# A change to a kernel

A Trainium2 kernel in raw Bass. Each change is traced through the code before it is run; then its result is given, and at the end why.

## The inputs

From the reference program:

~~~python
D_MODEL = 1024
BATCH = 1
SEQ = 256
DEPTH = 1
GRID_W = 64
SSM_HEADS = 16
SSM_HEAD_DIM = 64
SSM_INNER = SSM_HEADS * SSM_HEAD_DIM
SSM_GROUPS = 2
SSM_STATE = 128
SSM_CONV = 5
SSM_CHUNK = 128
CONV_CH = SSM_INNER + 2 * SSM_GROUPS * SSM_STATE
ATTN_HEADS = 8
ATTN_KV_HEADS = 2
ATTN_HEAD_DIM = 128
ATTN_Q_WIDTH = ATTN_HEADS * ATTN_HEAD_DIM
ATTN_KV_WIDTH = ATTN_KV_HEADS * ATTN_HEAD_DIM
ATTN_Q_BLOCK = 128
ROPE_THETA = 10000.0
ROPE_AXIS_DIM = ATTN_HEAD_DIM // 2
N_BRANCHES = 2
Z_END = SSM_INNER
XBC_END = Z_END + CONV_CH
DTF_END = XBC_END + SSM_HEADS
DTB_END = DTF_END + SSM_HEADS
Q_END = DTB_END + ATTN_Q_WIDTH
K_END = Q_END + ATTN_KV_WIDTH
V_END = K_END + ATTN_KV_WIDTH
IN_COLS = V_END + N_BRANCHES * D_MODEL
SPLITS = [Z_END, XBC_END, DTF_END, DTB_END, Q_END, K_END, V_END]
N_EXPERTS = 32
TOP_K = 4
D_EXPERT = D_MODEL
SWIGLU_LIMIT = 7.0
SWIGLU_ALPHA = 1.702
MOE_BLOCK = 128
NORM_EPS = 1e-6
kernel_name = "hybrid_ssd_axial_gqa_moe_encoder"
~~~

The reference program's inputs, by name, type and shape:

~~~text
x: float32 [1, 256, 1024]
g_mix: float32 [1, 1024]
w_in: float32 [1, 1024, 6176]
conv_w: float32 [1, 5, 1536]
conv_b: float32 [1, 1536]
dt_bias_f: float32 [1, 16]
dt_bias_b: float32 [1, 16]
a_log_f: float32 [1, 16]
a_log_b: float32 [1, 16]
d_skip: float32 [1, 16]
g_ssm: float32 [1, 1024]
q_norm_g: float32 [1, 128]
k_norm_g: float32 [1, 128]
w_br_ssm: float32 [1, 1024, 1024]
w_br_attn: float32 [1, 1024, 1024]
w_out: float32 [1, 1024, 1024]
g_ffn: float32 [1, 1024]
w_router: float32 [1, 1024, 32]
b_router: float32 [1, 32]
w_mlp1: float32 [1, 32, 1024, 2048]
b_mlp1: float32 [1, 32, 2048]
w_mlp2: float32 [1, 32, 1024, 1024]
b_mlp2: float32 [1, 32, 1024]
g_final: float32 [1024]
~~~

## The kernel

This version passes the check below. Parts that the changes do not touch are left out, as marked.

~~~python
import math
import concourse.bass as bass
from concourse import mybir
from contextlib import ExitStack
F32 = mybir.dt.float32
I32 = mybir.dt.int32
ALU = mybir.AluOpType
ACT = mybir.ActivationFunctionType
AXX = mybir.AxisListType.X
P = 128
D = 1024
SEQ = 256
TT = SEQ // P
KD = D // P
# ... lines 15 to 19 left out
XBC_TILES = (D + 2 * 2 * NST) // P
# ... lines 21 to 23 left out
XBC0 = D
# ... lines 25 to 27 left out
NE = 32
TOPK = 4
DE = D
LIMIT = 7.0
WARM = 4
ALPHA = 1.702
EPS = 1e-6
CAP = 64
NPASS = SEQ // CAP
# ... lines 37 to 40 left out
UNIT = KD * UW
RING_MIX = 10
SUMS = 4
RING = 16
PAIRS = RING // 2
# ... lines 46 to 52 stand in the diff
U_XBC, U_Z, U_K, U_Q, U_V, U_G, U_BA, U_BS, U_O = 0, 6, 10, 11, 15, 16, 24, 28, 32
N_MIX = 36
R_GMIX, R_GSSM, R_GFFN, R_CB, R_CW = 0, 8, 16, 24, 36
N_ROWS = R_CW + CONV * XBC_TILES
C_ID, C_ONE, C_LE = (P * i for i in range(3))
C_FIRST = 2 * P
C_IOTA = 3 * P
C_GE, C_NEGF, C_ZERO, C_NEGB = (C_IOTA + CAP + P * i for i in range(4))
# ... lines 61 to 64 left out
def shape_constants():
# ... lines 66 to 74 left out
    c[:, C_IOTA:C_IOTA + CAP] = np.arange(1, CAP + 1)[None, :]
# ... lines 76 to 87 left out
def encoder_layer(nc, x, g_mix, w_in, conv_w, conv_b, dt_bias_f, dt_bias_b, a_log_f, a_log_b, d_skip,
                  g_ssm, q_norm_g, k_norm_g, w_br_ssm, w_br_attn, w_out, g_ffn, w_router, b_router,
                  w_mlp1, b_mlp1, w_mlp2, b_mlp2, g_final, consts, out):
    with ExitStack() as ctx:
# ... lines 92 to 103 left out
        def sem(name):
            return ctx.enter_context(nc.semaphore(name))
        bank = [ctx.enter_context(nc.psum_tensor(f"bank{i}", [P, 512], F32)) for i in range(8)]
        ring = sb("ring", [P, RING, UNIT])
# ... lines 108 to 133 left out
        mix_only = sb("mix_only", [P, UNIT], at=place_of["cst"] + 4 * C_GE)
# ... lines 135 to 143 left out
        arena = sb("arena", [P, 10000])
# ... lines 145 to 157 left out
        slotW = arena[:, 0:512].rearrange("p (b t s) -> p b t s", b=2, t=TT)
        x32 = arena[:, 512:1024].rearrange("p (k s) -> p k s", k=KD)
        ga = arena[:, 1024:1536]
        ub = arena[:, 1536:2048]
        act32 = ub.rearrange("p (k s) -> p k s", k=KD)
        wT = arena[0:NE, 9536:9792]
        gfin = arena[:, 2048:3072]
        b2s = arena[0:NE, 2048:3072]
        grow = arena[NE:NE + 1, 2048:3072]
        sg = arena[:, 3072:3584]
        wide = arena[:, 3584:5632]
# ... lines 169 to 174 stand in the diff
                18: hT[:, :, :].rearrange("p k l -> p (k l)"), 19: xres[:, :, :].rearrange("p t d -> p (t d)")}
        lg36 = arena[:, 6912:6984].rearrange("p (t e) -> p t e", t=TT)
        lgt = lg36[:, :, 0:NE]
        left36 = arena[:, 6984:7056].rearrange("p (t e) -> p t e", t=TT)
        top8 = arena[:, 7056:7072].rearrange("p (t e) -> p t e", t=TT)
# ... lines 180 to 182 left out
        slot0 = slotW[:, 1, :, 0:CAP]
        m_leb = sb("m_leb", [P, P], BF16, at=place_of["arena"] + 4 * 9360)
        onesb = sb("onesb", [P, P], BF16, at=place_of["arena"] + 4 * 9424)
        msk = sb("msk", [P, TT, NE], BF16, at=place_of["arena"] + 4 * 9488)
        ssq = sb("ssq", [P, TT, 4], at=place_of["arena"] + 4 * 9520)
        hb1 = sb("hb1", [P, TT, D], BF16, at=place_of["arena"] + 4 * 7184)
        hb2 = sb("hb2", [P, TT, D], BF16, at=place_of["arena"] + 4 * (7184 + 1024))
        hb = (hb1, hb2, hb3)
        slotP = sb("slotP", [P, 2, TT, CAP], BF16, at=place_of["arena"] + 4 * (7184 + 2048))
# ... lines 192 to 195 left out
        ident = cst[:, C_ID:C_ID + P]
# ... lines 197 to 199 left out
        iota = cst[:, C_IOTA:C_IOTA + CAP]
        slot_full = [sem(f"slot_full{i}") for i in range(RING_MIX)]
        pair_full = [sem(f"pair_full{i}") for i in range(PAIRS)]
        half_full = [sem(f"half_full{h}") for h in range(2)]
# ... lines 204 to 235 left out
        w_ready = sem("w_ready"); wT_psum = sem("wT_psum"); wT_ready = sem("wT_ready")
        route_ready = sem("route_ready")
        p_ready = sem("p_ready"); x_psum = sem("x_psum"); x32_ready = sem("x32_ready")
        left_done = sem("left_done"); right_done = sem("right_done")
        left_h = sem("left_h"); right_h = sem("right_h")
# ... lines 241 to 247 stand in the diff
        over_wT = sem("over_wT"); over_step = sem("over_step"); over_left = sem("over_left")
        fsq_ready = sem("fsq_ready"); fr_ready = sem("fr_ready"); fin_ready = [sem(f"fin_ready{q}") for q in range(4)]
        def mix_slot(n):
            return n % RING_MIX
        def turn(g, first):
            return g - 2 if g >= PAIRS or not first else g
        def pair_at(g, first=False):
            return PAIR_ORDER[turn(g, first) % PAIRS]
        def unit_at(u, first=False):
            if first and u in AWAY:
                return AWAY[u]
            return ring[:, 2 * pair_at(u // 2, first) + u % 2, :]
        def mix_full(eng, n):
            eng.wait_ge(slot_full[mix_slot(n)], 16 * (n // RING_MIX + 1))
        def moe_full(eng, i, u):
            g = u // 2
            eng.wait_ge(pair_full[pair_at(g)], 16 * (turn(g, False) // PAIRS + 1) + i * (16 * BODY * EXP_PAIRS // PAIRS))
        def first_full(eng, u):
# ... lines 266 to 268 left out
            elif g in HALVED and u % 2 == 1:
                eng.wait_ge(half_full[HALVED.index(g)], 16)
            else:
                eng.wait_ge(pair_full[pair_at(g, True)], 16 * (turn(g, True) // PAIRS + 1))
        def unit_used(eng, i, u):
            eng.wait_ge(left_done, i * (BODY * EXP_UNITS) + (u + 1))
            eng.wait_ge(right_done, i * (BODY * EXP_UNITS) + (u + 1))
# ... lines 276 to 293 left out
                return cols(w_br_ssm[0], (n - U_BS) * UW)
            return cols(w_out[0], (n - U_O) * UW)
        w1v = w_mlp1[0].rearrange("e (a p j) n -> e a p (j n)", p=P, j=2)
        w2v = w_mlp2[0].rearrange("e (a p j) n -> e a p (j n)", p=P, j=4)
        def pair_src(e, r):
# ... lines 299 to 304 stand in the diff
            return w_mlp2[0].rearrange("e (a p h j) n -> e a h p (j n)", p=P, h=2, j=2)[e, r - KD // 2, h]
        def pair_dst(p):
            return ring[:, 2 * p:2 * p + 2, :].rearrange("p s n -> p (s n)")
        def k_view(s):
            return ring[:, s, :].rearrange("p (k n) -> p k n", k=KD)
# ... lines 310 to 328 left out
        def _(sp):
            def load_moe(i, g):
                p = pair_at(g)
                sp.dma_start(pair_dst(p), pair_src(i * BODY + g // EXP_PAIRS, g % EXP_PAIRS)).then_inc(pair_full[p], 16)
# ... lines 333 to 354 left out
            def load_first(g):
                p = pair_at(g, True)
                sp.dma_start(pair_dst(p), pair_src(g // EXP_PAIRS, g % EXP_PAIRS)).then_inc(pair_full[p], 16)
            def load_away(u):
                g = u // 2
                sp.dma_start(AWAY[u], half_src(g // EXP_PAIRS, g % EXP_PAIRS, u % 2)).then_inc(away_full, 16)
            sp.wait_ge(y_psum, KD)
            load_away(16)
            for g in range(PAIRS):
                first_free(pair_at(g, True))
# ... lines 365 to 369 left out
            for g in HALVED:
                p = pair_at(g, True)
                for h, done in ((0, pair_full[p]), (1, half_full[HALVED.index(g)])):
                    unit_used(sp, 0, 2 * (turn(g, True) - PAIRS) + h)
                    sp.dma_start(ring[:, 2 * p + h, :], half_src(g // EXP_PAIRS, g % EXP_PAIRS, h)).then_inc(done, 16)
            for g in range(HALVED[-1] + 1, BODY * EXP_PAIRS):
                t = turn(g, True) - PAIRS
                unit_used(sp, 0, 2 * (t + (2 if t >= PAIRS else 0)) + 1)
                load_first(g)
                if t == KD // 2 - 1:
                    sp.wait_ge(rows_done, 1)
                    sp.wait_ge(hb_ready, 1)
                    sp.wait_ge(res_ready, 1)
                    sp.wait_ge(away_full, 16 * 3)
                    load_away(19)
            with sp.Fori(1, NE // BODY - 1) as i:
                for g in range(BODY * EXP_PAIRS):
                    unit_used(sp, i, 2 * (g - PAIRS) + 1)
# ... lines 388 to 400 stand in the diff
                with sp.Fori(0, NE) as e:
                    for r in range(NPASS - 1):
                        sp.wait_ge(over_left, e * (NPASS - 1) + (r + 1))
                        sp.wait_ge(over_y, e * (NPASS - 1) + (r + 1))
                        for q in range(KD // 2):
                            sp.dma_start(pair_dst(q), pair_src(e, q)).then_inc(over_full, 16)
                        sp.wait_ge(over_h, e * (NPASS - 1) + (r + 1))
                        for q in range(2):
                            sp.dma_start(pair_dst(q), pair_src(e, KD // 2 + q)).then_inc(over_full, 16)
# ... lines 410 to 415 left out
        def _(pe):
# ... lines 417 to 420 left out
            for t in range(TT):
                pe.wait_ge(x_in[t], 16)
                for k in range(KD):
                    last = nc.tensor.transpose(bank[2 + k // 2][:, (k % 2) * 256 + t * P:(k % 2) * 256 + (t + 1) * P],
                                               xres[:, t, k * P:(k + 1) * P], ident)
# ... lines 426 to 429 left out
            nc.tensor.transpose(bank[6][:, 0:N_ROWS], prm[0:N_ROWS, :], ident[0:N_ROWS, 0:N_ROWS])
            for j in range(2):
                nc.tensor.transpose(bank[6][:, R_GFFN:R_GFFN + KD].rearrange("p (a j) -> p j a", j=2)[:, j, :], gfr[:, j, :], ident[0:4, 0:4])
            nc.tensor.transpose(bank[6][:, N_ROWS:N_ROWS + 8], dske[:, :], ident[0:8, 0:8]).then_inc(prm_ready, 1)
            pe.wait_ge(xr_ready, 1)
            for t in range(TT):
                last = nc.tensor.matmul(bank[7][:, t * P:(t + 1) * P], stat[:, t:t + 1].to_broadcast([P, P]), ident, start=True, stop=True)
# ... lines 437 to 639 left out
            def rows_in_sums(q, h):
                o = slice(h * 256, (h + 1) * 256)
                return nc.tensor.matmul(bank[SUMS + q][:, o], ident, fin(xres, q)[:, o], start=(h == 0), stop=False, skip_group_check=True)
# ... lines 643 to 654 left out
            def first_gather(k0, k1, b):
                for k in range(k0, k1):
                    for t in range(TT):
                        last = nc.tensor.matmul(bank[b][:, (k - k0) * CAP:(k - k0 + 1) * CAP], xres[:, t, (k // 2) * UW + k % 2:(k // 2 + 1) * UW:2],
                                                slot0[:, t, :], start=(t == 0), stop=(t == TT - 1))
                return last
            def gather(par, b):
                for k in range(KD):
                    for t in range(TT):
                        for part in (2, 1, 0):
                            last = nc.tensor.matmul(bank[b][:, k * CAP:(k + 1) * CAP], hb[part][:, t, k * P:(k + 1) * P],
# ... lines 666 to 674 stand in the diff
                return nc.tensor.matmul(bank[SUMS + q][:, :], wT_[rows, (q // 2) * P:(q // 2 + 1) * P],
                                        ysb[rows, :], start=False, stop=stop, skip_group_check=True)
# ... lines 677 to 692 stand in the diff
                w = unit_at(u, body0)
# ... lines 694 to 724 stand in the diff
                    last = nc.tensor.transpose(bank[3][0:NE, t * P:(t + 1) * P], wtok[:, t, 0:NE], ident)
                last.then_inc(wT_psum, 1)
            def bias_products(t):
                pe.wait_ge(wT_ready, 1)
                for hf in range(2):
# ... lines 730 to 735 left out
            def first_expert():
                pe.wait_ge(pw_ready, 1)
                for q in range(KD):
                    if q in (0, 2):
                        pe.wait_ge(x0_ready, 1 + q // 2)
                    if q == 2:
# ... lines 742 to 748 stand in the diff
                pe.wait_ge(hs_ready, 2)
                transposes(1).then_inc(t_psum, 1)
                pe.wait_ge(route_ready, 1)
                rows_in_sums(3, 0)
                rows_in_sums(3, 1).then_inc(rows_done, 1)
                pe.wait_ge(hb_ready, 3)
# ... lines 755 to 776 stand in the diff
                    if bias_too and q in (3, 5):
# ... lines 778 to 785 stand in the diff
                pe.wait_ge(ys_ready, e)
                for q in range(4):
# ... lines 788 to 797 stand in the diff
            first_expert()
            for c in range(1, BODY):
                expert(0, c, body0=True)
# ... lines 801 to 810 stand in the diff
            again = pe.value_load(over_i[0:1, 0:1], min_val=0, max_val=1)
            with pe.If(again > 0):
                nc.tensor.transpose(bank[3][:, 0:P], ident, ident).then_inc(over_left, 1)
                nc.tensor.transpose(bank[3][:, 0:P], ident, ident).then_inc(over_y, 1)
                with pe.Fori(0, NE) as e:
                    for r in range(NPASS - 1):
                        n = e * (NPASS - 1) + (r + 1)
                        pe.wait_ge(over_place, n)
                        gather(0, 3)
                        slot_transposes(0, 2).then_inc(over_x, 1)
                        pe.wait_ge(over_xr, n)
                        pe.wait_ge(over_full, n * (16 * EXP_PAIRS) - 16 * 2)
                        for k in range(KD):
                            cols_k = ring[:, k, :].rearrange("p (b a c i) -> p b a i c", b=2, a=2, i=4)
                            for m in range(16):
                                o = (m % KD) * CAP
                                last = nc.tensor.matmul(bank[m // 8][:, o:o + CAP],
                                                        cols_k[:, m // KD, m % 2, (m % KD) // 2, :], x32[:, k, :],
# ... lines 829 to 833 left out
                        pe.wait_ge(over_full, n * (16 * EXP_PAIRS))
                        for side in range(2):
                            for k in range(KD):
                                a, i = k // 4, k % 4
                                o = (i % 2) * D + side * 512
                                last = half_product(2, side, act32[:, 2 * i + a, :], ring[:, 2 * a + i // 2, o:o + 512],
                                                    k == 0, k == KD - 1)
                            if side == 0:
# ... lines 842 to 844 left out
                        for q in range(4):
                            last = combine(q, stop=True)
                        last.then_inc(over_c, 1)
        @block.scalar
        def _(act):
# ... lines 850 to 860 left out
            for b in range(2):
                act.wait_ge(xT_psum, 3 + b)
                nc.scalar.activation(hT[:, 4 + 2 * b:6 + 2 * b, :], bank[4 + b][:, :].rearrange("p (k l) -> p k l", k=2),
                                     ACT.Copy).then_inc(xT_high, 1)
            act.wait_ge(prm_ready, 1)
            nc.scalar.activation(prmT[:, :], bank[6][:, 0:N_ROWS + 8], ACT.Copy).then_inc(prm_taken, 1)
            act.dma_start(b1raw, b_mlp1[0]).then_inc(b1_in, 16)
            act.dma_start(wdt[:, :, :], w_in[0].rearrange("(k p) n -> p k n", p=P)[:, :, DT0:DT0 + 2 * NH]).then_inc(wdt_in, 16)
            at = 0
            for v in (dt_bias_f, dt_bias_b, a_log_f, a_log_b, b_router, k_norm_g, q_norm_g):
                act.dma_start(vec[:, at:at + v.shape[1]], v[0].partition_broadcast(P)).then_inc(vec_in, 16)
# ... lines 872 to 875 left out
            def b1_copy():
                act.wait_ge(prm_ready, 2)
                nc.scalar.activation(b1T[:, :, :], bank[7][:, :].rearrange("p (m e) -> p e m", m=16), ACT.Copy).then_inc(prm_taken, 1)
# ... lines 879 to 881 left out
            for u in range(6):
# ... lines 883 to 887 left out
                nc.scalar.activation(xp[:, u % 2, :, PAD:PAD + SEQ], bank[(U_XBC + u) % 2][:, :].rearrange("p (m l) -> p m l", m=2),
                                     ACT.Copy).then_inc(unit_taken, 1)
# ... lines 890 to 898 left out
            for b in range(4):
                act.wait_ge(xN_psum, b + 1)
                t = b // 2
                nc.scalar.activation(hN[:, t, (b % 2) * 512:(b % 2 + 1) * 512], bank[2 + b][:, :], ACT.Copy).then_inc(xN_ready, 1)
            for g in range(2):
                act.wait_ge(cb_psum, g + 1)
                nc.scalar.activation(cb[:, g, :, :], bank[6 + g][:, :].rearrange("p (i l) -> p i l", i=TT), ACT.Copy).then_inc(cb_ready, 1)
            act.wait_ge(dt_in, 1)
            act.wait_ge(vec_in, 16 * 7)
            nc.scalar.activation(dtu[:, :, :], dta[:, :, :], ACT.Exp, scale=-1.0).then_inc(dt_exp, 1)
            nc.scalar.activation(alog_b, alog_b, ACT.Exp).then_inc(dt_exp, 1)
            def qk_square(v, n):
                act.wait_ge(unit_done, n + 1)
                nc.scalar.activation(qk[:, :, v * 256:(v + 1) * 256], bank[n % 2][:, :].rearrange("p (t c) -> p t c", t=TT),
                                     ACT.Copy).then_inc(unit_taken, 1)
                act.wait_ge(unit_taken, n + 1)
                nc.scalar.activation(roped[:, :, v * 256:(v + 1) * 256], qk[:, :, v * 256:(v + 1) * 256], ACT.Square).then_inc(qsq_ready, 1)
            def qT_copy(v):
                act.wait_ge(qT_psum, v + 1)
                dst = kT if v == 0 else qT[:, 2 * v - 2:2 * v, :]
                nc.scalar.activation(dst, bank[2 + v % 4][:, :].rearrange("p (h l) -> p h l", h=2), ACT.Copy).then_inc(qT_ready, 1)
# ... lines 920 to 922 left out
            nc.scalar.activation(acsT[:, :], bank[7][0:96, 256:512], ACT.Copy).then_inc(acsT_ready, 1)
# ... lines 924 to 928 left out
            nc.scalar.activation(vN[:, :, :], bank[U_V % 2][:, :].rearrange("p (t c) -> p t c", t=TT), ACT.Copy).then_inc(unit_taken, 1)
# ... lines 930 to 945 left out
            for g in range(8):
                act.wait_ge(unit_done, U_G + g + 1)
                nc.scalar.activation(sig[:, 2 * g:2 * g + 2, :], bank[(U_G + g) % 2][:, :].rearrange("p (m l) -> p m l", m=2),
                                     ACT.Tanh, scale=0.5).then_inc(unit_taken, 1)
# ... lines 950 to 952 left out
                nc.scalar.activation(probT[:, :, :], bank[5][:, :].rearrange("p (i q) -> p i q", i=TT), ACT.Copy).then_inc(probT_ready, 1)
# ... lines 954 to 957 left out
                nc.scalar.activation(qT[:, g, :], bank[6][:, 0:256], ACT.Copy).then_inc(o_ready, 1)
# ... lines 959 to 962 left out
                nc.scalar.activation(xbcT[:, g, :], xbcT[:, g, :], ACT.Copy, scale=prmT[:, R_GSSM + g:R_GSSM + g + 1]).then_inc(yg_ready, 1)
            act.wait_ge(ssq_psum, 1)
            nc.scalar.activation(stat[:, 34:36], bank[7][:, 256:288].rearrange("p (t a) -> p a t", t=TT)[:, 0, :],
                                 ACT.Copy, bias=EPS, scale=1.0 / D).then_inc(ssq_ready, 1)
            act.wait_ge(rB_psum, 1)
            nc.scalar.activation(rB, bank[7][:, 256:512], ACT.Copy).then_inc(rB_ready, 1)
# ... lines 969 to 974 left out
            nc.scalar.activation(x1T[:, KD - 1, :], bank[0][:, 0:256], ACT.Copy,
                                 scale=prmT[:, R_GFFN + KD - 1:R_GFFN + KD]).then_inc(x1T_last, 1)
            act.wait_ge(x1r_ready, 1)
            for t in range(TT):
                last = nc.scalar.activation(in_row_order(hb1[:, t, :]), by_row_pairs(xres[:, t, :]), ACT.Copy, scale=stat[:, 20 + t:21 + t])
            last.then_inc(hb_ready, 1)
# ... lines 981 to 984 left out
            act.wait_ge(res_ready, 1)
            nc.scalar.activation(hb2[:, :, :], wide, ACT.Copy).then_inc(hb_ready, 1)
            act.wait_ge(res_ready, 2)
            nc.scalar.activation(hb3[:, :, :], wide, ACT.Copy).then_inc(hb_ready, 1)
            act.wait_ge(hb_ready, 3)
# ... lines 990 to 996 stand in the diff
                    nc.scalar.activation(wT[:, :], bank[3][0:NE, 0:SEQ], ACT.Copy).then_inc(wT_ready, 1)
# ... lines 998 to 1026 stand in the diff
                with act.Fori(0, NE) as e:
                    for r in range(NPASS - 1):
                        n = e * (NPASS - 1) + (r + 1)
                        act.wait_ge(over_x, n)
                        nc.scalar.activation(slotWT, bank[2][:, 0:256], ACT.Copy).then_inc(over_wT, 1)
                        act.wait_ge(over_ga, n)
                        nc.scalar.activation(sg, ga, ACT.Sigmoid, scale=ALPHA).then_inc(over_sg, 1)
                        act.wait_ge(over_left, n + 1)
                        act.wait_ge(over_y, n + 1)
                        nc.scalar.activation(ysb, bank[2][:, :], ACT.Copy).then_inc(over_ys, 1)
                        act.wait_ge(over_c, n)
            for q in range(4):
                act.wait_ge(c_psum, q + 1)
                nc.scalar.activation(wide[:, q * 512:(q + 1) * 512], bank[SUMS + q][:, :], ACT.Square, accum_out=stat[:, 28 + q:29 + q]).then_inc(fsq_ready, 1)
            for t in range(TT):
# ... lines 1042 to 1044 left out
                nc.scalar.activation(fin(hN, q), fin(hN, q), ACT.Copy, scale=stat[:, 36 + t:37 + t]).then_inc(fin_ready[q], 1)
        @block.gpsimd
        def _(pool):
# ... lines 1048 to 1053 left out
            def rsqrt_mean(o, n, count):
                link(nc.gpsimd.tensor_scalar(stat[:, o:o + n], stat[:, o:o + n], 1.0 / count, EPS, ALU.mult, ALU.add))
                return nc.gpsimd.tensor_tensor(stat[:, o:o + n], stat[:, o:o + n], stat[:, 40:40 + n], ALU.pow)
            pool.wait_ge(xsq_ready, 2)
            rsqrt_mean(0, TT, D).then_inc(xr_ready, 1)
# ... lines 1059 to 1061 left out
            for g in range(8):
                pool.wait_ge(ysq_ready, g + 1)
                nc.gpsimd.tensor_tensor(sqacc, sqacc, sqb, ALU.add).then_inc(ysq_added, 1)
# ... lines 1065 to 1068 left out
            rsqrt_mean(20, TT, D).then_inc(x1r_ready, 1)
# ... lines 1070 to 1075 left out
        def _(dve):
# ... lines 1077 to 1080 left out
            V.tensor_copy(dske[:, :].rearrange("j (h p) -> j h p", h=2),
                          dskr[:, :].unsqueeze(2).to_broadcast([8, 2, HD])).then_inc(dsk_ready, 1)
# ... lines 1083 to 1095 left out
            V.tensor_tensor(sel[:, :], sel[:, :], cst[0:96, C_ID + 64:C_ID + 96], ALU.add).then_inc(sel_ready, 1)
# ... lines 1097 to 1128 left out
            def rope(v):
# ... lines 1130 to 1134 left out
                V.tensor_reduce(ss, new, AXX, ALU.add).then_inc(qr_ready, 1)
# ... lines 1136 to 1149 left out
                V.tensor_tensor(new, new, tmp, ALU.add).then_inc(roped_ready, 1)
# ... lines 1151 to 1162 left out
            def seg_mask(g):
                for hh in range(2):
# ... lines 1165 to 1172 left out
                    V.scalar_tensor_tensor(e[:, 512:768], b[:, 256:512], b1, cst[:, C_ZERO:C_ZERO + 256], ALU.add, ALU.add).then_inc(seg_masked, 1)
# ... lines 1174 to 1204 left out
            for g in range(8):
# ... lines 1206 to 1209 left out
                V.scalar_tensor_tensor(xbcT[:, g, :], xbcT[:, g, :], prmT[:, N_ROWS + g:N_ROWS + g + 1], bank[7][:, 0:256],
                                       ALU.mult, ALU.add).then_inc(yz_ready, 1)
# ... lines 1212 to 1217 left out
            for u in range(4):
                n = U_BA + u
                dve.wait_ge(unit_done, n + 1)
                V.scalar_tensor_tensor(hT[:, 2 * u:2 * u + 2, :], sig[:, KD + 2 * u:KD + 2 * u + 2, :], 1.0,
                                       bank[n % 2][:, :].rearrange("p (m l) -> p m l", m=2), ALU.add, ALU.mult).then_inc(unit_taken, 1)
# ... lines 1223 to 1229 left out
            for u in range(4):
# ... lines 1231 to 1236 left out
                V.tensor_tensor(hT[:, 2 * u:2 * u + 2, :], hT[:, 2 * u:2 * u + 2, :], s, ALU.add).then_inc(mix_ready, 1)
# ... lines 1238 to 1243 left out
            V.memset(slotWT, 0.0).then_inc(pw_ready, 1)
# ... lines 1245 to 1247 left out
            for u in range(4):
# ... lines 1249 to 1251 left out
                V.scalar_tensor_tensor(x_, bank[n % 2][:, :].rearrange("p (t c) -> p t c", t=TT), 0.5, x_,
                                       ALU.mult, ALU.add).then_inc(unit_taken, 1)
# ... lines 1254 to 1256 left out
            V.tensor_reduce(stat[:, 20:22], ssq[:, :, :], AXX, ALU.add).then_inc(x1sum_ready, 1)
# ... lines 1258 to 1280 left out
            last.then_inc(p_ready, 1)
# ... lines 1282 to 1291 left out
            def first_residual(t):
                dve.wait_ge(hb_ready, 1)
# ... lines 1294 to 1302 left out
            first_residual(1).then_inc(res_ready, 1)
            dve.wait_ge(x_psum, 1)
            first_tokens(4, KD, 3).then_inc(x32_ready, 1)
            link(V.tensor_reduce(cnt[:, 0:1], bank[7][:, 2 * NE:3 * NE], AXX, ALU.max))
            link(V.tensor_scalar(cnt[:, 1:2], cnt[:, 0:1], float(CAP), None, ALU.is_gt))
            V.tensor_copy(over_i[:, :], cnt[:, 1:2]).then_inc(route_ready, 1)
            dve.wait_ge(w_ready, 1)
            for t in range(TT):
                for hf in range(2):
                    V.tensor_scalar(slotW[:, 0, t, hf * CAP:(hf + 1) * CAP], iota, rankm[:, t, 0:1], wtok[:, t, 0:1],
                                    ALU.is_equal, ALU.mult)
            dve.wait_ge(hb_ready, 2)
            dve.wait_ge(res_ready, 1)
            V.tensor_tensor(hs3, hs3, hb2[:, :, :], ALU.subtract).then_inc(res_ready, 1)
            def place(e, c, shift=0):
                for t in range(TT):
                    rk = rankm[:, t, bass.ds(e, 1)]
                    wk = wtok[:, t, bass.ds(e, 1)]
                    if shift:
                        link2(V.tensor_scalar(shifted[:, t:t + 1], rk, -float(shift), None, ALU.add))
                        rk = shifted[:, t:t + 1]
                    V.tensor_scalar(slotP[:, c % 2, t, :], iota, rk, None, ALU.is_equal)
                    V.tensor_scalar(slotW[:, c % 2, t, 0:CAP], iota, rk, wk, ALU.is_equal, ALU.mult)
                    last = V.tensor_scalar(slotW[:, c % 2, t, CAP:P], iota, rk, wk, ALU.is_equal, ALU.mult)
                return last
# ... lines 1328 to 1334 stand in the diff
                g_, u_, s_ = side(ga), side(ub), side(sg)
# ... lines 1336 to 1342 stand in the diff
                dve.wait_ge(ga_ready, 2 * e + (h + 1))
                step(V.scalar_tensor_tensor(u_, u_, 1.0, g_, ALU.add, ALU.mult))
                dve.wait_ge(sg_ready, 2 * e + (h + 1))
                V.tensor_tensor(u_, u_, s_, ALU.mult).then_inc(actT_ready, 1)
            def gate_up(step, e, ga_sem):
                bias = b1T[:, bass.ds(e, 1), :].rearrange("p a m -> p (a m)")
                V.tensor_tensor(ga.rearrange("p (m s) -> p m s", m=KD), bank[0][:, :].rearrange("p (m s) -> p m s", m=KD),
                                bias[:, 0:KD].unsqueeze(2).to_broadcast([P, KD, CAP]), ALU.add)
                step(V.tensor_tensor(ub.rearrange("p (m s) -> p m s", m=KD), bank[1][:, :].rearrange("p (m s) -> p m s", m=KD),
                                     bias[:, KD:2 * KD].unsqueeze(2).to_broadcast([P, KD, CAP]), ALU.add))
                V.tensor_scalar(ga, ga, LIMIT, None, ALU.min).then_inc(ga_sem, 1)
                step(V.tensor_scalar(ub, ub, LIMIT, -LIMIT, ALU.min, ALU.max))
                step(V.scalar_tensor_tensor(ub, ub, 1.0, ga, ALU.add, ALU.mult))
            def expert(i, c, final):
                e = i * BODY + c
                step = chain(dve, moe_dve_step, e * LINKS)
                if not final:
# ... lines 1360 to 1366 stand in the diff
                assert step.count[0] == LINKS
            LINKS = 2 * 4
            with dve.Fori(0, NE // BODY - 1) as i:
                for c in range(BODY):
                    expert(i, c, False)
# ... lines 1372 to 1377 stand in the diff
            with dve.If(again > 0):
                with dve.Fori(0, NE) as e:
                    for r in range(NPASS - 1):
                        n = e * (NPASS - 1) + (r + 1)
                        link2 = chain(dve, over_step, e * (OSTEPS * (NPASS - 1)) + r * OSTEPS)
                        place(e, 0, (r + 1) * CAP).then_inc(over_place, 1)
# ... lines 1384 to 1388 left out
                        V.tensor_tensor(ub, ub, sg, ALU.mult).then_inc(over_act, 1)
# ... lines 1390 to 1392 left out
            for t in range(TT):
                dve.wait_ge(c_psum, 2 * t + 2)
# ... lines 1395 to 1399 left out
_INS = ["x", "g_mix", "w_in", "conv_w", "conv_b", "dt_bias_f", "dt_bias_b", "a_log_f", "a_log_b", "d_skip",
        "g_ssm", "q_norm_g", "k_norm_g", "w_br_ssm", "w_br_attn", "w_out", "g_ffn", "w_router", "b_router",
        "w_mlp1", "b_mlp1", "w_mlp2", "b_mlp2", "g_final"]
_OUT = ((1, SEQ, D), "float32")
# ... lines 1404 to 1421 left out
~~~

## The check

Each version is built for the chip and then run in the instruction-level simulator with its race detector on. The run must end, and the outputs must be finite and agree with the reference within bounds. A version can fail by a data race, a semaphore race, a deadlock, NaN or inf, wrong values, a read of memory that it has not written, or a refusal by the build. The simulator fills memory that was never written with NaN and refuses most reads of bytes that still belong to an earlier tile.

## Change 1, to the kernel above

~~~diff
--- before.py
+++ after.py
@@ -46,7 +46,6 @@
 PAIR_ORDER = (7, 3, 4, 0, 6, 5, 1, 2)
 EXP_UNITS = 12
 EXP_PAIRS = EXP_UNITS // 2
-SPLIT_PAIRS = (KD // 2 - 1, EXP_PAIRS - 1)
 HALVED = (PAIRS + 2, PAIRS + 3)
 BODY = 4
 BF16 = mybir.dt.bfloat16
@@ -169,6 +168,8 @@
         hb3 = sb("hb3", [P, TT, D], BF16, at=place_of["arena"] + 4 * 3584)
         hs = arena[:, 4608:5632]
         ysb = arena[:, 5632:6144]
+        ub_last = arena[:, 6144:6656]
+        act32_last = ub_last.rearrange("p (k s) -> p k s", k=KD)
         slotWT = arena[:, 6656:6912]
         lastWT = arena[:, 9536:9792]
         AWAY = {16: mix_only[:, :], 17: hN[:, :, :].rearrange("p t d -> p (t d)"),
@@ -241,7 +242,7 @@
         ga_ready = sem("ga_ready"); sg_ready = sem("sg_ready"); actT_ready = sem("actT_ready")
         hs_ready = sem("hs_ready"); t_psum = sem("t_psum")
         pw_psum = sem("pw_psum"); pw_ready = sem("pw_ready")
-        hb_ready = sem("hb_ready"); res_ready = sem("res_ready"); ys_ready = sem("ys_ready"); c_psum = sem("c_psum")
+        hb_ready = sem("hb_ready"); res_ready = sem("res_ready"); ys_ready = sem("ys_ready"); ysr_ready = sem("ysr_ready"); c_psum = sem("c_psum")
         over_full = sem("over_full"); over_place = sem("over_place"); over_x = sem("over_x"); over_xr = sem("over_xr")
         over_h = sem("over_h"); over_ga = sem("over_ga"); over_sg = sem("over_sg"); over_act = sem("over_act")
         over_y = sem("over_y"); over_ys = sem("over_ys"); over_c = sem("over_c")
@@ -299,6 +300,16 @@
             if r < KD // 2:
                 return w1v[bass.ds(e, 1), r, :, :].rearrange("a p n -> (a p) n")
             return w2v[bass.ds(e, 1), r - KD // 2, :, :].rearrange("a p n -> (a p) n")
+        def row_src(e, r, h, j):
+            return w_mlp2[0].rearrange("e (a p h j) n -> e a h j p n", p=P, h=2, j=2)[e, r - KD // 2, h, j]
+        def last_src(g):
+            up, down = KD // 2, EXP_PAIRS - KD // 2
+            if g < 2 * EXP_PAIRS:
+                return NE - BODY + g // EXP_PAIRS, g % EXP_PAIRS
+            g -= 2 * EXP_PAIRS
+            if g < 2 * up:
+                return NE - 2 + g // up, g % up
+            return NE - 2 + (g - 2 * up) // down, up + (g - 2 * up) % down
         def half_src(e, r, h):
             if r < KD // 2:
                 return w_mlp1[0].rearrange("e (a p j) n -> e a j p n", p=P, j=2)[e, r, h]
@@ -388,13 +399,14 @@
                     load_moe(i, g)
             for g in range(BODY * EXP_PAIRS):
                 unit_used(sp, NE // BODY - 1, 2 * (g - PAIRS) + 1)
-                r = g - (BODY - 1) * EXP_PAIRS
-                if r in SPLIT_PAIRS:
-                    p = pair_at(g)
-                    sp.dma_start(ring[:, 2 * p, :], half_src(NE - 1, r, 0)).then_inc(pair_full[p], 16)
-                    sp.dma_start(ring[:, 2 * p + 1, :], half_src(NE - 1, r, 1)).then_inc(half_full[SPLIT_PAIRS.index(r)], 16)
+                p = pair_at(g)
+                e, r = last_src(g)
+                if g == BODY * EXP_PAIRS - 1:
+                    sp.dma_start(ring[:, 2 * p, :], half_src(e, r, 0)).then_inc(pair_full[p], 16)
+                    for j in range(2):
+                        sp.dma_start(ring[:, 2 * p + 1, j * D:(j + 1) * D], row_src(e, r, 1, j)).then_inc(half_full[j], 16)
                 else:
-                    load_moe(NE // BODY - 1, g)
+                    sp.dma_start(pair_dst(p), pair_src(e, r)).then_inc(pair_full[p], 16)
             sp.wait_ge(route_ready, 1)
             again = sp.value_load(over_i[0:1, 0:1], min_val=0, max_val=1)
             with sp.If(again > 0):
@@ -666,9 +678,9 @@
                                                     slotP[:, par, t, :], start=(t == 0 and part == 2),
                                                     stop=(t == TT - 1 and part == 0))
                 return last
-            def slot_transposes(par, b):
+            def slot_transposes(par, b, at=0):
                 for t in range(TT):
-                    last = nc.tensor.transpose(bank[b][:, t * P:(t + 1) * P], slotW[:, par, t, :], ident)
+                    last = nc.tensor.transpose(bank[b][:, at + t * P:at + (t + 1) * P], slotW[:, par, t, :], ident)
                 return last
             def combine(q, stop=False, wT_=slotWT):
                 rows = slice((q % 2) * CAP, (q % 2 + 1) * CAP)
@@ -677,16 +689,8 @@
             def half_product(b, side, tokens, w, start, stop):
                 return nc.tensor.matmul(bank[b][side * CAP:(side + 1) * CAP, :], tokens, w,
                                         start=start, stop=stop, skip_group_check=True)
-            def last_full(q):
-                if q // 2 in SPLIT_PAIRS and q % 2 == 1:
-                    pe.wait_ge(half_full[SPLIT_PAIRS.index(q // 2)], 16 * 2)
-                else:
-                    moe_full(pe, NE // BODY - 1, (BODY - 1) * EXP_UNITS + q)
-            def up_unit(i, c, q, final=False, body0=False):
-                u = c * EXP_UNITS + q
-                if final:
-                    last_full(q)
-                elif body0:
+            def up_unit(i, u, q, up=0, body0=False):
+                if body0:
                     first_full(pe, u)
                 else:
                     moe_full(pe, i, u)
@@ -694,31 +698,29 @@
                 for b in range(2):
                     for side, half_done, unit_half in ((0, left_h, left_done), (1, right_h, right_done)):
                         n = 2 * b + side
-                        mm = half_product(b, side, x32[:, q, :], w[:, n * 512:(n + 1) * 512], q == 0, q == KD - 1)
+                        mm = half_product(up + b, side, x32[:, q, :], w[:, n * 512:(n + 1) * 512], q == 0, q == KD - 1)
                         if b == 0 and q == KD - 1:
                             mm.then_inc(half_done, 1)
                         if b == 1:
                             mm.then_inc(unit_half, 1)
-            def down_unit(i, c, q, final=False, body0=False):
-                u = c * EXP_UNITS + q
-                j = q - KD
-                if final:
-                    last_full(q)
-                elif body0:
+            def down_unit(i, u, j, to=2, act_=act32, rows_apart=False, body0=False):
+                if body0:
                     first_full(pe, u)
-                else:
+                elif not rows_apart:
                     moe_full(pe, i, u)
                 w = unit_at(u, body0)
                 for ii in range(2):
+                    if rows_apart:
+                        pe.wait_ge(half_full[ii], 16 * 2)
                     for side, unit_half in ((0, left_done), (1, right_done)):
                         o = ii * D + side * 512
-                        mm = half_product(2, side, act32[:, 2 * (2 * (j % 2) + ii) + j // 2, :], w[:, o:o + 512],
+                        mm = half_product(to, side, act_[:, 2 * (2 * (j % 2) + ii) + j // 2, :], w[:, o:o + 512],
                                           j == 0 and ii == 0, j == 3 and ii == 1)
                         if ii == 1:
                             mm.then_inc(unit_half, 1)
-            def transposes(b):
+            def transposes(b, up=0):
                 for j in range(4):
-                    last = nc.tensor.transpose(bank[b][:, j * P:(j + 1) * P], hs[:, b * 512 + j * P:b * 512 + (j + 1) * P], ident)
+                    last = nc.tensor.transpose(bank[up + b][:, j * P:(j + 1) * P], hs[:, b * 512 + j * P:b * 512 + (j + 1) * P], ident)
                 return last
             def weights_T():
                 for t in range(TT):
@@ -742,7 +744,7 @@
                         first_gather(4, KD, 3).then_inc(x_psum, 1)
                     if q == 4:
                         pe.wait_ge(x32_ready, 1)
-                    up_unit(0, 0, q, body0=True)
+                    up_unit(0, q, q, body0=True)
                 rows_in_sums(2, 1)
                 pe.wait_ge(hs_ready, 1)
                 transposes(0).then_inc(t_psum, 1)
@@ -755,22 +757,21 @@
                 pe.wait_ge(p_ready, 2)
                 gather(1, 3).then_inc(x_psum, 1)
                 down_units(0, 0, body0=True)
-            def down_units(i, c, final=False, body0=False):
+            def down_units(i, c, body0=False):
                 e = i * BODY + c
-                for q in range(KD, EXP_UNITS):
-                    if q == KD:
+                for j in range(4):
+                    if j == 0:
                         pe.wait_ge(actT_ready, 2 * e + 1)
-                    elif q == KD + 2:
+                    elif j == 2:
                         pe.wait_ge(actT_ready, 2 * e + 2)
-                        if not final:
-                            slot_transposes(c % 2, 1).then_inc(pw_psum, 1)
-                    down_unit(i, c, q, final, body0)
-            def expert(i, c, final=False, body0=False, bias_too=False, gain_too=False):
+                        slot_transposes(c % 2, 1).then_inc(pw_psum, 1)
+                    down_unit(i, c * EXP_UNITS + KD + j, j, body0=body0)
+            def expert(i, c, body0=False, bias_too=False, gain_too=False):
                 e = i * BODY + c
                 pe.wait_ge(pw_ready, e + 1)
                 pe.wait_ge(x32_ready, e + 1)
                 for q in range(KD):
-                    up_unit(i, c, q, final, body0)
+                    up_unit(i, c * EXP_UNITS + q, q, body0=body0)
                     if bias_too and q == 1:
                         pe.wait_ge(late_in, 16 * 3)
                         weights_T()
@@ -778,8 +779,6 @@
                         bias_products(q // 4)
                     if gain_too and q in (1, 3):
                         gain_rows(q // 2)
-                    if final and q == 5:
-                        slot_transposes(c % 2, 3).then_inc(pw_psum, 1)
                 for b in range(2):
                     pe.wait_ge(hs_ready, 2 * e + (b + 1))
                     transposes(b).then_inc(t_psum, 1)
@@ -788,10 +787,47 @@
                     combine(q)
                 if gain_too:
                     pe.wait_ge(gfin_ready, 2)
-                if not final:
-                    pe.wait_ge(p_ready, e + 2)
-                    gather((c + 1) % 2, 3).then_inc(x_psum, 1)
-                down_units(i, c, final, body0)
+                pe.wait_ge(p_ready, e + 2)
+                gather((c + 1) % 2, 3).then_inc(x_psum, 1)
+                down_units(i, c, body0)
+            def last_two():
+                i, e = NE // BODY - 1, NE - 2
+                u0 = (BODY - 2) * EXP_UNITS
+                pe.wait_ge(pw_ready, e + 1)
+                pe.wait_ge(x32_ready, e + 1)
+                for q in range(KD):
+                    up_unit(i, u0 + q, q)
+                for b in range(2):
+                    pe.wait_ge(hs_ready, 2 * e + (b + 1))
+                    transposes(b).then_inc(t_psum, 1)
+                pe.wait_ge(ys_ready, e)
+                for q in range(4):
+                    combine(q)
+                pe.wait_ge(p_ready, e + 2)
+                gather((e + 1) % 2, 3).then_inc(x_psum, 1)
+                pe.wait_ge(x32_ready, e + 2)
+                for q in range(KD):
+                    up_unit(i, u0 + KD + q, q, up=2)
+                    if q == 2:
+                        pe.wait_ge(actT_ready, 2 * e + 2)
+                        slot_transposes(e % 2, 1).then_inc(pw_psum, 1)
+                        slot_transposes((e + 1) % 2, 1, at=256).then_inc(pw_psum, 1)
+                for b in range(2):
+                    pe.wait_ge(hs_ready, 2 * (e + 1) + (b + 1))
+                    transposes(b, up=2).then_inc(t_psum, 1)
+                for j in range(4):
+                    down_unit(i, u0 + 2 * KD + j, j, to=0)
+                pe.wait_ge(pw_ready, NE + 1)
+                for j in range(4):
+                    if j == 0:
+                        pe.wait_ge(actT_ready, 2 * NE - 1)
+                    elif j == 2:
+                        pe.wait_ge(actT_ready, 2 * NE)
+                    down_unit(i, u0 + 2 * KD + 4 + j, j, to=1, act_=act32_last, rows_apart=(j == 3))
+                    if j == 0:
+                        pe.wait_ge(ys_ready, NE - 1)
+                        for q in range(4):
+                            combine(q)
             pe.wait_ge(p_ready, 1)
             first_gather(0, 2, 3).then_inc(x0_psum, 1)
             first_gather(2, 4, 2).then_inc(x0_psum, 1)
@@ -801,10 +837,11 @@
             with pe.Fori(1, NE // BODY - 1) as i:
                 for c in range(BODY):
                     expert(i, c)
-            for c in range(BODY):
-                expert(NE // BODY - 1, c, final=(c == BODY - 1), bias_too=(c == 0), gain_too=(c == 1))
+            for c in range(BODY - 2):
+                expert(NE // BODY - 1, c, bias_too=(c == 0), gain_too=(c == 1))
+            last_two()
             pe.wait_ge(ys_ready, NE)
-            pe.wait_ge(pw_ready, NE + 1)
+            pe.wait_ge(ysr_ready, 1)
             for q in range(4):
                 combine(q, stop=True, wT_=lastWT).then_inc(c_psum, 1)
             pe.wait_ge(route_ready, 1)
@@ -990,7 +1027,21 @@
             nc.scalar.activation(stat[:, 24:25], stat[:, 40:41], ACT.Sigmoid)
             act.dma_start(b2s, b_mlp2[0]).then_inc(late_in, 16)
             act.dma_start(grow, g_final).then_inc(late_in, 16)
-            def expert(i, c, final=False, bias_too=False, gain_too=False):
+            def hidden_copies(i, e, u, up=0):
+                act.wait_ge(left_h, e + 1)
+                act.wait_ge(right_h, e + 1)
+                nc.scalar.activation(hs[:, 0:512].rearrange("q (i p) -> q i p", i=4),
+                                     bank[up][:, :].rearrange("q (p i) -> q i p", i=4), ACT.Copy).then_inc(hs_ready, 1)
+                unit_used(act, i, u)
+                nc.scalar.activation(hs[:, 512:1024].rearrange("q (i p) -> q i p", i=4),
+                                     bank[up + 1][:, :].rearrange("q (p i) -> q i p", i=4), ACT.Copy).then_inc(hs_ready, 1)
+            def gate_sigmoids(e):
+                for h in range(2):
+                    act.wait_ge(ga_ready, 2 * e + (h + 1))
+                    nc.scalar.activation(sg.rearrange("p (i a s) -> p i a s", i=4, a=2)[:, :, h, :],
+                                         ga.rearrange("p (i a s) -> p i a s", i=4, a=2)[:, :, h, :], ACT.Sigmoid,
+                                         scale=ALPHA).then_inc(sg_ready, 1)
+            def expert(i, c, bias_too=False, gain_too=False):
                 e = i * BODY + c
                 if bias_too:
                     act.wait_ge(wT_psum, 1)
@@ -998,29 +1049,32 @@
                 for h in range(2 if gain_too else 0):
                     act.wait_ge(gain_psum, h + 1)
                     nc.scalar.activation(gfin[:, h * 512:(h + 1) * 512], bank[3][:, :], ACT.Copy, scale=float(D) ** 0.5).then_inc(gfin_ready, 1)
-                def slot_copy():
-                    act.wait_ge(pw_psum, e + 1)
-                    nc.scalar.activation(lastWT if final else slotWT, bank[3 if final else 1][:, 0:256], ACT.Copy).then_inc(pw_ready, 1)
-                act.wait_ge(left_h, e + 1)
-                act.wait_ge(right_h, e + 1)
-                nc.scalar.activation(hs[:, 0:512].rearrange("q (i p) -> q i p", i=4),
-                                     bank[0][:, :].rearrange("q (p i) -> q i p", i=4), ACT.Copy).then_inc(hs_ready, 1)
-                unit_used(act, i, c * EXP_UNITS + KD - 1)
-                nc.scalar.activation(hs[:, 512:1024].rearrange("q (i p) -> q i p", i=4),
-                                     bank[1][:, :].rearrange("q (p i) -> q i p", i=4), ACT.Copy).then_inc(hs_ready, 1)
-                for h in range(2):
-                    act.wait_ge(ga_ready, 2 * e + (h + 1))
-                    nc.scalar.activation(sg.rearrange("p (i a s) -> p i a s", i=4, a=2)[:, :, h, :],
-                                         ga.rearrange("p (i a s) -> p i a s", i=4, a=2)[:, :, h, :], ACT.Sigmoid,
-                                         scale=ALPHA).then_inc(sg_ready, 1)
-                slot_copy()
+                hidden_copies(i, e, c * EXP_UNITS + KD - 1)
+                gate_sigmoids(e)
+                act.wait_ge(pw_psum, e + 1)
+                nc.scalar.activation(slotWT, bank[1][:, 0:256], ACT.Copy).then_inc(pw_ready, 1)
                 unit_used(act, i, c * EXP_UNITS + EXP_UNITS - 1)
                 nc.scalar.activation(ysb, bank[2][:, :], ACT.Copy).then_inc(ys_ready, 1)
+            def last_two():
+                i, e = NE // BODY - 1, NE - 2
+                u0 = (BODY - 2) * EXP_UNITS
+                hidden_copies(i, e, u0 + KD - 1)
+                gate_sigmoids(e)
+                act.wait_ge(pw_psum, e + 2)
+                nc.scalar.activation(slotWT, bank[1][:, 0:256], ACT.Copy).then_inc(pw_ready, 1)
+                nc.scalar.activation(lastWT, bank[1][:, 256:512], ACT.Copy).then_inc(pw_ready, 1)
+                hidden_copies(i, e + 1, u0 + 2 * KD - 1, up=2)
+                gate_sigmoids(e + 1)
+                unit_used(act, i, u0 + 2 * KD + 3)
+                nc.scalar.activation(ysb, bank[0][:, :], ACT.Copy).then_inc(ys_ready, 1)
+                unit_used(act, i, BODY * EXP_UNITS - 1)
+                nc.scalar.activation(ysb[:, 0:256], bank[1][:, 0:256], ACT.Copy).then_inc(ys_ready, 1)
             with act.Fori(0, NE // BODY - 1) as i:
                 for c in range(BODY):
                     expert(i, c)
-            for c in range(BODY):
-                expert(NE // BODY - 1, c, final=(c == BODY - 1), bias_too=(c == 0), gain_too=(c == 1))
+            for c in range(BODY - 2):
+                expert(NE // BODY - 1, c, bias_too=(c == 0), gain_too=(c == 1))
+            last_two()
             act.wait_ge(route_ready, 1)
             again = act.value_load(over_i[0:1, 0:1], min_val=0, max_val=1)
             with act.If(again > 0):
@@ -1328,7 +1382,7 @@
             def tokens_in(b):
                 return V.tensor_tensor(x32, bank[b][:, :].rearrange("p (k s) -> p k s", k=KD),
                                        prmT[:, R_GFFN:R_GFFN + KD].unsqueeze(2).to_broadcast([P, KD, CAP]), ALU.mult)
-            def activations(step, e, h):
+            def activations(step, e, h, up=0, ub=ub):
                 bias = b1T[:, bass.ds(e, 1), :].rearrange("p a m -> p (a m)")
                 def side(x):
                     return x.rearrange("p (i a s) -> p i a s", i=4, a=2)[:, :, h, :]
@@ -1336,7 +1390,7 @@
                 for o, b in ((g_, 0), (u_, 1)):
                     bias_h = bias[:, b * KD:(b + 1) * KD].rearrange("p (i a) -> p i a", a=2)[:, :, h:h + 1]
                     dve.wait_ge(t_psum, 2 * e + (b + 1))
-                    step(V.tensor_tensor(o, side(bank[b][:, :]), bias_h.to_broadcast([P, 4, CAP]), ALU.add))
+                    step(V.tensor_tensor(o, side(bank[up + b][:, :]), bias_h.to_broadcast([P, 4, CAP]), ALU.add))
                     if b == 0:
                         V.tensor_scalar(g_, g_, LIMIT, None, ALU.min).then_inc(ga_ready, 1)
                 step(V.tensor_scalar(u_, u_, LIMIT, -LIMIT, ALU.min, ALU.max))
@@ -1360,7 +1414,7 @@
                     dve.wait_ge(pw_ready, e + 1)
                     place(e + 1, c + 1).then_inc(p_ready, 1)
                 for h in range(2):
-                    activations(step, e, h)
+                    activations(step, e, h, *((2, ub_last) if final else ()))
                 if not final:
                     dve.wait_ge(x_psum, e + 2)
                     tokens_in(3).then_inc(x32_ready, 1)
@@ -1372,6 +1426,8 @@
             for c in range(BODY - 1):
                 expert(NE // BODY - 1, c, False)
             expert(NE // BODY - 1, BODY - 1, True)
+            unit_used(dve, NE // BODY - 1, BODY * EXP_UNITS - 1)
+            V.tensor_copy(ysb[:, 256:512], bank[1][:, 256:512]).then_inc(ysr_ready, 1)
             OSTEPS = TT + 3
             dve.wait_ge(route_ready, 1)
             again = dve.value_load(over_i[0:1, 0:1], min_val=0, max_val=1)
~~~

### Trace

1. The hunks in order.
- `SPLIT_PAIRS` removed.
- `ub_last`, `act32_last` at arena 6144:6656.
- New semaphore `ysr_ready`.
- `row_src` and `last_src` reorder the last body's loads: up 30, up 31, down 30, down 31.
- SP: the last pair is split into a half on `pair_full` and two rows on `half_full[0..1]`.
- PE helpers gain `at`, `up`, `to`, `act_`, `rows_apart`; `last_full` goes.
- PE `expert` loses `final`; new `last_two` uses banks 0 to 3; the tail waits on `ysr_ready`.
- ACT: helpers split out, new `last_two`; the final copy is `ysb[:, 0:256]` from bank 1.
- DVE: expert 31 reads banks 2, 3 into `ga` and `ub_last`; new copy of `bank[1][:, 256:512]` into `ysb[:, 256:512]`.

2. Space and legality. `ysb` ends at 6144 and `slotWT` starts at 6656, so `ub_last` overlaps no printed expert-phase name. DVE writes both halves of it before `actT_ready` reaches 63 and 64, which PE awaits at j=0 and j=2; j=0,1 read indices 0,2,4,6 (side 0), j=2,3 the odd ones. The new copy has one PSUM input and an fp32 SBUF output.

3. Loads. i=7, u0=24. `last_src`: g=12..15 give (30, 0..3), g=16..19 give (31, 0..3), g=20,21 give (30, 4..5), g=22,23 give (31, 4..5). PE uses units 24..31, 32..39, 40..43, 44..47 in that order, so the `left_done`/`right_done` counts still follow unit numbers. `half_full[j]` gets 16 from `HALVED` and 16 at g=23, meeting the wait for 32. With `rows_apart`, unit 47 is g=23, slot 2p+1, and each row has its own semaphore. Unit 46 waits on `pair_full` as before. `row_src` row 4p+2+j matches `half_src` h=1.

4. Counts. `pw_psum` is 30 after expert 29, then 31 and 32; ACT waits for e+2=32. `pw_ready` starts at 1 from the memset, is 31 after expert 29, then 32 and 33; PE waits for NE+1=33. `hs_ready`, `t_psum` and `actT_ready` reach 61, 62 and then 63, 64. `ys_ready` is 30, 31, 32. Is there a cycle at `pe.wait_ge(actT_ready, 62)` in q==2? It needs `t_psum` 62 and ACT's `gate_sigmoids(30)`, both earlier in their streams. DVE's `tokens_in(3)` follows `activations` of expert 30, so `x32_ready` 32 already implies 62. No cycle forms.

5. Banks 2 and 3 for expert 31's up products. Bank 2 was last read by ACT's `ysb` copy of expert 29, behind `ys_ready` 30, which PE awaits first. Bank 3 was read by `tokens_in(3)`, behind `x32_ready` 32. ACT's copy of bank 2 waits on `left_h`/`right_h` 32, its copy of bank 3 on unit 39. `transposes(b, up=2)` wait on `hs_ready` 63 and 64. The `hs` rewrite follows `left_h` 32, a later PE completion than the transposes of expert 30.

6. Banks 0 and 1 as down targets. Bank 1 takes the slot transposes after `actT_ready` 62, so DVE's reads are done. Nothing accumulates there, so two transposes groups in one bank do no harm. `down_unit(to=0)` follows that same wait. `down_unit(to=1)` follows `pw_ready` 33, so both ACT copies are complete. `ub` stays intact for down 30 because expert 31 writes `ub_last`. `ga` and `sg` reuse keeps the per-expert chain of waits.

7. `slotWT`, `lastWT`, `ysb`. ACT overwrites `slotWT` after `pw_psum` 32, issued after the combines of expert 29. `lastWT` aliases `wT`; its last reader is `bias_products` in expert 28, earlier on PE than that increment. The combine of expert 30 follows `ys_ready` 31 and `pw_ready` 33. It is issued after j=0; the final `ysb` writes wait for unit 47, issued later, and the Trainium skill, TensorE page, states that matmuls finish in program order. These close.

8. The two final copies. ACT: `unit_used(act, i, 47)` then `nc.scalar.activation(ysb[:, 0:256], bank[1][:, 0:256], ACT.Copy)`. DVE: `unit_used(dve, 7, 47)` then `V.tensor_copy(ysb[:, 256:512], bank[1][:, 256:512])`. Both wait for `left_done` and `right_done` to reach 7·48+48=384 and nothing else. Both read all 128 partitions of bank 1. Does any semaphore order one against the other? `ys_ready` 32 and `ysr_ready` 1 are awaited only by PE. The Trainium skill, PSUM page, states that a ScalarE read and a VectorE read of one bank and quadrant at once raise `PSUM_COLLISION`, disjoint columns included, and that colliding reads return wrong data. The two reads are released by the same increments, so they overlap. This is an unordered PSUM bank conflict.

9. The overflow branch after the new copy. PE there runs `transpose(bank[3]...)` and `gather(0, 3)`; DVE's reads of bank 3 for expert 31 precede `actT_ready` 64, awaited by PE. Bank 2's DVE reads precede it too. Bank 1 is rewritten only after `ysr_ready`. ACT's `slotWT` write there follows `over_x`, after all combines. DVE's `place(e, 0, ...)` rewrites `slotW[:, 0]`, last read by `slot_transposes(0, 1)` and done before unit 47 completes, which DVE now awaits. The final `combine` reads `ysb` after both `ys_ready` 32 and `ysr_ready` 1. The removed wait `pw_ready` 33 now stands inside `last_two`.

10. SP slot reuse. Load g waits on `unit_used` 2(g−8)+1; g=20 needs unit 25, g=23 needs unit 31, all earlier in PE's order than the units they feed. The removed `last_full` carried only the `half_full` and `moe_full` waits, both replaced in step 3.

11. Weighing. Counts, load order, buffers and the ordering of banks 0 to 3 against PE all close on printed waits, so a deadlock or wrong values from the reordering is not expected. The one open fault is step 8: ACT and DVE read bank 1 together with no ordering between them, on every schedule unordered and likely simultaneous. The forecast is a failure as a PSUM bank conflict, classed as a data race; the remaining doubt is whether the detector reports a read against a read at disjoint columns.

Verdict before the run: it fails with a data race (chance of passing: 42 in 100).

### Result

The version failed with a data race.

~~~text
PsumBankConflict: PSUM bank conflict (core 0): DVE READ(bank1) and the earlier Activation READ(bank1) both use PSUM bank 1, partitions 0-31, and nothing orders them: the earlier instruction is Activation instruction #352 and engine DVE is only synchronized with Activation instructions through #351.
Prior Instruction I-4427 : ACT Activation wait:S[right_done]>=384 out=[dt.float32@arena_75_set+5632:[[10000, 128], [1, 256]]] in=[dt.float32@bank1_set:[[512, 128], [1, 256]], 0, 1, 0] func=ActivationFunctionType.Copy  update:S[ys_ready]++1
Current Instruction I-5798 : DVE TensorCopy wait:S[right_done]>=384 out=[dt.float32@arena_75_set+5888:[[10000, 128], [1, 256]]] in=[dt.float32@bank1_set+256:[[512, 128], [1, 256]]]  update:S[ysr_ready]++1
~~~

## Trying a fix

Step 8 found this: Activation #352 is the `ysb[:, 0:256]` copy, and DVE I-5798 is the `ysb[:, 256:512]` copy. Both wait only for 384, so DVE knows Activation through #351. DVE must await `ys_ready` at 32, which #352 raises.

~~~diff
--- before.py
+++ after.py
@@ -1428,4 +1428,5 @@
             expert(NE // BODY - 1, BODY - 1, True)
             unit_used(dve, NE // BODY - 1, BODY * EXP_UNITS - 1)
+            dve.wait_ge(ys_ready, NE)
             V.tensor_copy(ysb[:, 256:512], bank[1][:, 256:512]).then_inc(ysr_ready, 1)
             OSTEPS = TT + 3
~~~

`ys_ready` reaches 30 after expert 29, 31 after the bank 0 copy and 32 only when ACT's bank 1 read completes, so the two reads can no longer overlap. ACT's last copy waits for nothing from the DVE copy, so no cycle forms, and both halves remain split between the engines. The remaining risk is a second fault behind this one, in the reordered loads or the overflow branch, but the printed waits of those paths close. Chance of passing: 88 in 100.

The patched version passed the check.

The run confirms that waiting for `ys_ready` at 32 orders the two reads of bank 1; the patched version was not run on a chip. It is a cure and keeps the split and the reordered loads, but gives up the overlap of the two copies. "DVE must await" is too strong: ACT could instead await `ysr_ready` before its copy, or copy the whole bank alone.

## Why change 1 failed

The rule comes from the Trainium skill, "PSUM — Partial Sum Buffer": two engines may not access one bank and 32-partition quadrant at once, disjoint columns included. Before the change, ACT alone copied all of `bank[2]` into `ysb`. A chip would be harmed too (not run): overlapping reads raise `PSUM_COLLISION`, status 1004, and mostly return wrong data, here into `ysb`.

The trace in hindsight. Step 8 decided it: it set the two final copies side by side, found no semaphore between them and applied the bank and quadrant rule.

The first result settles the doubt of step 11: the detector does report a read against a read at disjoint columns of one bank. The patched version keeps the reordered loads and the new use of banks 0 to 3, which supports steps 3 to 7 and 10 for the simulator only. No second fault was named.

Two steps rested on left-out lines: step 2, since some arena names are not printed, and step 7, since the read of `wT` in `bias_products` is not printed.

To carry over. When a change splits the evacuation of a PSUM result between ScalarE and VectorE, check whether both parts lie in the same bank and quadrant; a shared wait on the producer does not order the two readers, and disjoint columns do not protect them.
